# A change to a kernel

A Trainium2 kernel in raw Bass. Each change is traced through the code before it is run; then its result is given, and at the end why.

## The inputs

From the reference program:

~~~python
D_MODEL = 2048
BATCH = 1
SEQ = 256
DEPTH = 1
DEC_BATCH = 8
DEC_SEQ = 8
PAST_LEN = 2048
PAGE_SIZE = 128
HEAD_DIM = 64
ATTN_WIDTH = D_MODEL // 2
N_HEADS_A = ATTN_WIDTH // HEAD_DIM
N_KV_HEADS = 4
GQA = N_HEADS_A // N_KV_HEADS
KV_WIDTH = N_KV_HEADS * HEAD_DIM
CMP_BLOCK = 32
CMP_STRIDE = 16
SEL_BLOCK = 64
SEL_TOPK = 16
WINDOW = 512
SEL_Q_BLOCK = 32
WIN_Q_BLOCK = 128
NUM_BUCKETS = 32
MAX_DISTANCE = 128
SSM_WIDTH = D_MODEL // 4
SSM_GROUP = 16
SSM_GROUPS = SSM_WIDTH // SSM_GROUP
SSM_STATE = 64
GMLP_WIDTH = D_MODEL // 4
GMLP_GROUPS = 4
GMLP_GROUP_DIM = GMLP_WIDTH // GMLP_GROUPS
CHUNK = 128
MIX_WIDTH = ATTN_WIDTH + SSM_WIDTH + GMLP_WIDTH
IN_SPLITS = (ATTN_WIDTH, 6 * KV_WIDTH, 3 * N_HEADS_A, SSM_WIDTH, GMLP_WIDTH, GMLP_WIDTH)
IN_WIDTH = ATTN_WIDTH + 6 * KV_WIDTH + 3 * N_HEADS_A + SSM_WIDTH + 2 * GMLP_WIDTH
MOE_GROUPS = 4
EXPERTS_PER_GROUP = 4
N_EXPERTS = MOE_GROUPS * EXPERTS_PER_GROUP
INNER_TOP_K = 2
D_EXPERT = D_MODEL // 4
EPS = 1e-6
~~~

The reference program's inputs, by name, type and shape:

~~~text
x_prompt: float32 [1, 256, 2048]
x_sample: float32 [8, 8, 2048]
cache_kv_cmp: float32 [160, 1, 128, 4, 2, 64]
cache_kv_sel: float32 [160, 1, 128, 4, 2, 64]
cache_kv_win: float32 [8, 1, 512, 4, 2, 64]
state_ssm_re: float32 [8, 1, 32, 64]
state_ssm_im: float32 [8, 1, 32, 64]
page_table: int32 [8, 16]
rel_bias: float32 [32, 16]
norm_mix: float32 [1, 2048]
w_in: float32 [1, 2048, 4144]
qk_norm: float32 [1, 4, 64]
cmp_pos: float32 [1, 2, 32, 64]
cmp_w1: float32 [1, 2, 2048, 64]
cmp_w2: float32 [1, 2, 64, 64]
ssm_a_re: float32 [1, 32, 64]
ssm_a_im: float32 [1, 32, 64]
ssm_log_dt: float32 [1, 32]
ssm_b_re: float32 [1, 32, 64, 16]
ssm_b_im: float32 [1, 32, 64, 16]
ssm_c_re: float32 [1, 32, 16, 64]
ssm_c_im: float32 [1, 32, 16, 64]
ssm_d: float32 [1, 512]
ssm_glu_w: float32 [1, 512, 512]
ssm_glu_b: float32 [1, 512]
gmlp_norm: float32 [1, 512]
gmlp_ws: float32 [1, 4, 128, 128]
gmlp_bs: float32 [1, 4, 128]
out_norm: float32 [1, 2048]
w_out: float32 [1, 2048, 2048]
norm_ffn: float32 [1, 2048]
router_group_w: float32 [1, 2048, 4]
router_group_b: float32 [1, 4]
router_expert_w: float32 [1, 4, 2048, 4]
router_expert_b: float32 [1, 4, 4]
expert_w1: float32 [1, 16, 2048, 512]
expert_w3: float32 [1, 16, 2048, 512]
expert_w2: float32 [1, 16, 512, 2048]
~~~

## The kernel

This version passes the check below. Parts that the changes do not touch are left out, as marked.

~~~python
from contextlib import ExitStack
import numpy as np
import concourse.bass as bass
from concourse import mybir
F32 = mybir.dt.float32
F32R = mybir.dt.float32r
I32 = mybir.dt.int32
ALU = mybir.AluOpType
ACT = mybir.ActivationFunctionType
AX_X = mybir.AxisListType.X
P = 128
D = 2048
KT = D // P
SEQ, NB, NS = 256, 8, 8
NTS = NB * NS
T = SEQ + NTS
# ... lines 17 to 21 left out
HD, NQ, NKV, G = 64, 16, 4, 4
AW, KVW = 1024, 256
WIN = 512
SELB, TOPK = 64, 16
NBLK = (PAST + NS + SELB - 1) // SELB
NC_S = (PAST - 32) // 16 + 1
NC_P = (SEQ - 32) // 16 + 1
IN_W = 4144
O_Q, O_KV, O_GATE, O_U, O_UG, O_VG = 0, 1024, 2560, 2608, 3120, 3632
SCALE = HD ** -0.5
EPS = 1e-6
NEG = -1e30
D0 = WIN + NS - 1
LB = D0 + SEQ
TRI = 3 * P - 1
# ... lines 37 to 43 left out
def constants():
# ... lines 45 to 79 left out
    at, off = {}, 0
    for k, a in c.items():
        pack[:a.shape[0], off:off + a.shape[1]] = a
        at[k] = (off, a.shape[0], a.shape[1])
# ... lines 84 to 93 left out
def view(ap, *dims):
    return bass.AP(ap.tensor, ap.offset, [list(ap.ap[0])] + [list(d) for d in dims])
def dram(ap, offset, *dims):
    return bass.AP(ap.tensor, offset, [list(d) for d in dims])
class Chain:
    def __init__(self, eng, sem, base=0):
        self.eng, self.sem, self.base, self.n = eng, sem, base, 0
# ... lines 101 to 104 left out
    def wait(self, n=None):
# ... lines 106 to 118 left out
def split_turned_act(act, jobs, tmp, sems, high_T):
    turned, stored, high, low = sems
# ... lines 121 to 125 left out
def split_turned_dve(dve, jobs, bank, tmp, gain, sems, high_T, low_T):
    turned, stored, high, low = sems
# ... lines 128 to 132 left out
    for n, (t, k0) in enumerate(jobs):
        r = ROWS[t]
        dve.wait_ge(turned, n + 1)
        if n >= 2:
            dve.wait_ge(low, n - 1)
        dve.tensor_tensor(tmp[n % 2][:, :, :r], view(bank(n), (P, 4), (1, r)), view(gain(k0), (1, 4), (0, r)), ALU.mult).then_inc(stored, 1)
# ... lines 139 to 141 left out
def phase_norm_in(nc, m, io):
    with ExitStack() as ctx:
# ... lines 144 to 149 left out
        rstd = ctx.enter_context(nc.sbuf_tensor("norm_rstd", [P, 3], F32))
        tps = ctx.enter_context(nc.psum_tensor("norm_tps", [P, 4, 512], F32))
        const_in, feat_in, gain_in = m.sem("const_in"), m.sem("feat_in"), m.sem("gain_in")
        x_in = [m.sem(f"x_in{t}") for t in range(3)]
        eps_set, feat_turned, feat_ready = m.sem("eps_set"), m.sem("feat_turned"), m.sem("feat_ready")
# ... lines 155 to 160 stand in the diff
        C = m.const
        @block.sync
        def _(sp):
            for t in range(3):
# ... lines 165 to 170 stand in the diff
                src = io[name]
                sp.dma_start(frow[o:o + rows, :], dram(src, 0, (P, rows), (1, P))).then_inc(feat_in, 16)
# ... lines 173 to 185 stand in the diff
                dve.reciprocal(rstd[:r, t:t + 1], rms[:r, t:t + 1]).then_inc(rstd_ready, 1)
                dve.wait_ge(rstd_ready, t + 1)
                dve.tensor_scalar(h[:r, t, :], x[:r, t, :], rstd[:r, t:t + 1], None, ALU.mult).then_inc(h_ready, 1)
            dve.wait_ge(feat_ready, 1)
# ... lines 190 to 192 left out
        def _(act):
            act.wait_ge(eps_set, 2)
            for t in range(3):
# ... lines 196 to 201 left out
                act.activation(rms[:r, t:t + 1], ssq[:r, t:t + 1], ACT.Sqrt, bias=m.eps[:r, :], scale=1.0 / D).then_inc(rms_ready, 1)
            split_turned_act(act, jobs, tmp, sems, m.hTh)
        @block.tensor
        def _(pe):
# ... lines 206 to 211 stand in the diff
                pe.wait_ge(h_ready, t + 1)
                if n >= 2:
                    pe.wait_ge(stored, n - 1)
# ... lines 215 to 218 left out
                mm.then_inc(turned, 1)
# ... lines 220 to 273 left out
def stream_act(act, z, copy_out):
# ... lines 275 to 278 left out
    act.sem_inc(z.used, 4)
# ... lines 280 to 285 left out
def phase_project(nc, m, io):
    with ExitStack() as ctx:
        acc = [[ctx.enter_context(nc.psum_tensor(f"proj_acc{c}{t}", [P, 512], F32)) for t in range(3)] for c in range(2)]
        highs = [ctx.enter_context(nc.sbuf_tensor(f"w_in_high{q}", [P, 4, PCH], F32)) for q in range(4)]
        lows = [ctx.enter_context(nc.sbuf_tensor(f"w_in_low{q}", [P, 4, PCH], F32)) for q in range(4)]
        free_v, free_a = m.sem("proj_acc_free_v"), m.sem("proj_acc_free_a")
        second = [ctx.enter_context(nc.sbuf_tensor(f"proj_second{c}", [NTS, PCH], F32)) for c in range(2)]
        z = Stream(m, "proj", NPCH // 2, PCH, io["w_in"], lambda k: m.hTh[:, k, :], lambda k: m.hTl[:, k, :], m.wslot, highs, lows, m.w_in_landed)
# ... lines 294 to 299 stand in the diff
        @block.gpsimd
# ... lines 301 to 306 left out
        def _(dve):
# ... lines 308 to 314 left out
            dve.sem_inc(free_v, 2)
            stream_dve(dve, z, copy_out)
        @block.scalar
        def _(act):
# ... lines 319 to 321 left out
            act.sem_inc(free_a, 2)
# ... lines 323 to 331 left out
def compress_weights(sp, m, io):
    for kv in range(2):
        for half in range(2):
            col = (half ^ kv) * HD
            sp.dma_start(m.w1[:, kv, :, col:col + HD],
                         dram(io["cmp_w1"], (kv * 2048 + half * 1024) * HD, (HD, P), (P * HD, 8), (1, HD))).then_inc(m.cmp_w_in, 16)
# ... lines 338 to 344 stand in the diff
class Sequence:
# ... lines 346 to 362 left out
def phase_compress(nc, m, io):
    kv_flat = NKV * 2 * HD
    with ExitStack() as ctx:
        sb = lambda n, sh: ctx.enter_context(nc.sbuf_tensor(n, sh, F32))
        psm = lambda n, sh: ctx.enter_context(nc.psum_tensor(n, sh, F32))
        xT, late, pre, gel = sb("cmp_xT", [P, 4 * 8 * P]), sb("cmp_late_half", [P, 512]), sb("cmp_pre", [P, 512]), sb("cmp_gelu", [P, 512])
        ksq, kinv = sb("cmp_ksq", [P, 2 * NC_S]), sb("cmp_kinv", [P, 2 * NC_S])
# ... lines 370 to 376 stand in the diff
        turned, stored_v, stored_a = n_("turned"), n_("stored_v"), n_("stored_a")
# ... lines 378 to 384 stand in the diff
        late_rows = (slice(HD, P), slice(0, HD))
        rows = (slice(0, HD), slice(HD, P))
        @block.sync
        def _(sp):
            for t in range(2):
                sp.dma_start(dram(io["p_kv_cmp"], t * P * kv_flat, (kv_flat, P), (1, kv_flat)),
# ... lines 391 to 404 stand in the diff
                sp.dma_start(view(m.cmp_pages[0][:, 0, r2 * HD:], (P, 8), (1, HD)),
                             dram(io["p_kv_cmp"], r2 * 512, (1024, P), (HD, 8), (1, HD))).then_inc(m.p_pages_in, 16)
        @block.gpsimd
        def _(pool):
            for b in range(1, NB):
                if b > 1:
                    pool.wait_ge(turned, seqs[b - 2].end)
                load_compress_pages(pool, m, io, b, 1)
        @block.tensor
        def _(pe):
# ... lines 415 to 418 left out
            def turn(q, kv):
                for g in range(q.tiles):
# ... lines 421 to 425 left out
                    mm.then_inc(turned, 1)
            def turn_heads(q, t):
                r = ROWS[t]
                pe.wait_ge(pairs_ready, t + 1)
                for g in range(4):
# ... lines 431 to 433 left out
                    mm.then_inc(turned, 1)
# ... lines 435 to 456 left out
                mm.then_inc(made, 1)
# ... lines 458 to 467 stand in the diff
                    half = (n // 8) ^ kv
# ... lines 469 to 475 stand in the diff
                    pe.wait_ge(m.p_pages_in, 32)
# ... lines 477 to 491 left out
        def store_turned(eng, copy, q, kv, me, sem):
            for g in range(q.tiles):
                n = q.first[kv] + g
                if n % 2 == me:
                    eng.wait_ge(turned, n + 1)
                    copy(xT[:, g * 512:(g + 1) * 512], tps[:, n % 4, :]).then_inc(sem, 1)
        def store_heads(eng, copy, q, t, me, sem):
            for g in range(4):
                n = q.heads + g
                if n % 2 == me:
                    eng.wait_ge(turned, n + 1)
                    copy(m.qkT[:, 3 * g:3 * g + 3, t * P:t * P + ROWS[t]], view(tps[:, n % 4, :], (P, 3), (1, ROWS[t]))).then_inc(sem, 1)
        @block.vector
        def _(dve):
# ... lines 506 to 526 left out
                dve.scalar_tensor_tensor(out=q.kc, in0=q.kc, scalar=gain, in1=kinv[:, :n], op0=ALU.mult, op1=ALU.mult).then_inc(k_step, 1)
            def head_squares(t):
# ... lines 529 to 536 stand in the diff
                dve.wait_ge(head_sum, t + 1)
            def head_pairs(t):
                r = ROWS[t]
                q = view(m.proj[:r, t, O_Q:], (HD, NQ), (1, HD))
# ... lines 541 to 546 left out
                if t:
                    dve.wait_ge(turned, seqs[HEADS_IN[t - 1]].heads + 4)
                for p in range(2):
                    v.mark(dve.tensor_tensor(view(hw[:r, 8 * p, :], (HD, 2), (2 * HD, G), (1, HD)),
                                             view(m.proj[:r, t, O_Q + p * 512:], (G * HD, 2), (HD, G), (1, HD)),
                                             view(m.qkg[:r, 0, :], (0, 2), (0, G), (1, HD)), ALU.mult))
# ... lines 553 to 560 stand in the diff
                store_turned(dve, dve.tensor_copy, q, 0, 0, stored_v)
                if s == 1:
# ... lines 563 to 630 left out
def phase_prompt_attention(nc, m, io):
    steps = [(t, h) for t in range(2) for h in range(NKV)]
    kv_flat = NKV * 2 * HD
# ... lines 634 to 640 stand in the diff
        pT, pTc = sb("pa_pT", [P, 4, 512]), sb("pa_pTc", [NC_P, 512])
        osw, oc = sb("pa_osw", [P, 2, G * HD]), sb("pa_oc", [P, G * HD])
        S = ctx.enter_context(nc.psum_tensor("pa_S", [P, 4, 512], F32))
        X = ctx.enter_context(nc.psum_tensor("pa_X", [P, 512], F32))
        tps = ctx.enter_context(nc.psum_tensor("pa_tps", [P, 2, 512], F32))
        O = ctx.enter_context(nc.psum_tensor("pa_O", [P, 512], F32))
        bias_tri = sb("pa_bias", [P, NQ, 2 * P])
        near = sb("bias_new_keys", [P, NS])
        qz = sb("pa_q_padded", [P, NQ, 2 * P])
        n_ = lambda n: m.sem("pa_" + n)
# ... lines 651 to 656 stand in the diff
            return [(0, 0)] + [(br, kt) for br in (1, 2) for kt in range(t + 1)]
        first = [0]
        for t, h in steps:
            first.append(first[-1] + len(groups(t)))
        @block.sync
        def _(sp):
            sp.wait_ge(m.rep_out, 16)
            sp.dma_start(bias_tri[:], dram(io["bias_rep"], P - 1, (NQ * TRI - 1, P), (TRI, NQ), (1, 2 * P))).then_inc(tri_in, 16)
            sp.dma_start(io["gate_rows"], m.proj[:NTS, 2, O_GATE:O_GATE + 48]).then_inc(gate_out, 16)
            for i in range(NS):
                to = slice(i, P, NS)
                sp.dma_start(m.bias_win[to, :], dram(io["bias_rows"], NS - 1 - i, (LB, NQ), (1, WIN))).then_inc(bias_in, 16)
                sp.dma_start(near[to, :], dram(io["bias_rows"], D0 - i, (LB, NQ), (1, NS))).then_inc(bias_in, 16)
                sp.dma_start(m.bias_cmp[to, NC_S - 7:], dram(io["bias_rows"], D0 - 97 - i, (LB, NQ), (16, 7))).then_inc(bias_in, 16)
            sp.wait_ge(gate_out, 16)
            for i in range(NS):
                for br in range(3):
                    sp.dma_start(m.gate_s[i:P:NS, br, :],
                                 dram(io["gate_rows"], i * 48 + br * NQ, (1, NQ), (48 * NS, NB))).then_inc(gate_in, 16)
# ... lines 676 to 692 left out
        def _(pe):
            def score(i):
                t, h = steps[i]
# ... lines 696 to 713 stand in the diff
                    score(i + 1)
                pe.wait_ge(probs, i + 1)
                for j, (br, kt) in enumerate(groups(t)):
                    n = first[i] + j
                    if n >= 2:
                        pe.wait_ge(stored, n - 1)
                    for g in range(G):
# ... lines 721 to 733 stand in the diff
                    for br in (1, 2):
                        for kt in range(t + 1):
                            v = O_KV + br * kv_flat + h * 2 * HD + HD
                            mm = pe.matmul(O[:, (br - 1) * 256 + g * HD:(br - 1) * 256 + (g + 1) * HD],
                                           pT[:, (br - 1) * 2 + kt, g * P:(g + 1) * P], m.proj[:, kt, v:v + HD],
# ... lines 739 to 741 left out
        def _(dve):
            v = Chain(dve, v_step)
            dve.wait_ge(q_zeroed, 1)
            for hh in range(2):
                rows = slice(hh * HD, hh * HD + HD)
                for p in range(2):
# ... lines 748 to 767 stand in the diff
                dve.wait_ge(neg_max, i + 1)
            logits_and_maxima(0)
            for i, (t, h) in enumerate(steps):
                if i + 1 < len(steps):
# ... lines 772 to 783 left out
                dve.tensor_tensor(o, oc[:], osw[:, 1, :], ALU.add).then_inc(o_read, 1)
                dve.wait_ge(o_read, i + 1)
# ... lines 786 to 790 left out
        def _(pool):
            pool.memset(qz[:], 0.0).then_inc(q_zeroed, 1)
        @block.scalar
        def _(act):
# ... lines 795 to 801 stand in the diff
                    for br in range(2):
                        c = 4 + br * G + g
                        e = act.activation(L[:, br, g, :nk], L[:, br, g, :nk], ACT.Exp, bias=nmx[i % 2][:, c:c + 1], accum_out=den[i % 2][:, c:c + 1])
                e.then_inc(probs, 1)
            exps(0)
            for i, (t, h) in enumerate(steps):
                nc_ = NC_P if t else 7
                for j, (br, kt) in enumerate(groups(t)):
                    n = first[i] + j
                    act.wait_ge(turned, n + 1)
                    if i:
                        act.wait_ge(pv, i)
                    if br:
                        act.copy(pT[:, (br - 1) * 2 + kt, :], tps[:, n % 2, :]).then_inc(stored, 1)
                    else:
                        act.copy(pTc[:nc_, :], tps[:nc_, n % 2, :]).then_inc(stored, 1)
# ... lines 818 to 823 left out
class Turned:
    def __init__(self, order, turned0, v0, a0):
        self.at, self.order = {}, order
# ... lines 827 to 833 left out
    def turned(self, name):
# ... lines 835 to 853 left out
def phase_sample_attention(nc, m, io):
    kv_flat = NKV * 2 * HD
    NK = PAST + NTS
    with ExitStack() as ctx:
        sb = lambda n, sh: ctx.enter_context(nc.sbuf_tensor(n, sh, F32))
# ... lines 859 to 862 left out
        Ls, Lw, Lc = sb("sel_logits", [P, NK]), sb("win_logits", [P, WIN + NTS]), sb("cmp_logits", [P, NC_S])
# ... lines 864 to 868 left out
        psm = lambda n, sh: ctx.enter_context(nc.psum_tensor(n, sh, F32))
        tps, S, X, O = psm("sa_tps", [P, 2, 512]), psm("sa_S", [P, 4, 512]), psm("sa_X", [P, 512]), psm("sa_O", [P, 512])
        n_ = lambda n: m.sem("sa_" + n)
        k_in, v_in, wk_in, wv_in = ((n_(x + "_in"), pool_in) for x, pool_in in zip(("sel_k", "sel_v", "win_k", "win_v"), m.pool_in))
        pages_used, wrows_used = n_("pages_used"), n_("wrows_used")
        q_ready, x_ready, turned, stored_v, stored_a = n_("q_ready"), n_("x_ready"), n_("turned"), n_("stored_v"), n_("stored_a")
# ... lines 875 to 881 left out
        stored = {"v": stored_v, "a": stored_a}
        STEP = len(SA_NOW + SA_NEXT + SA_LAST + SA_CMP)
        KEYS_AT = len(SA_NOW + SA_NEXT)
        def load(eng, half, b, kv, wrows, wsem, rows, sem, free=None):
# ... lines 886 to 896 left out
        def load_keys(eng, half, b, free=None):
# ... lines 898 to 1014 left out
        def copy_turned(eng, copy, g, name):
# ... lines 1016 to 1030 left out
            else:
                lo, w = int(name[1]) * 4, 3 if name == "p3" else 4
# ... lines 1033 to 1189 left out
    sb = lambda n, sh: scope.enter_context(nc.sbuf_tensor(n, sh, F32, side="right"))
# ... lines 1191 to 1205 left out
def phase_s5(nc, m, io):
    with ExitStack() as ctx:
        sb = lambda n, sh: ctx.enter_context(nc.sbuf_tensor(n, sh, F32))
        ldt, braw, craw, h0r, glu, in_done = m.s5_ldt, m.s5_b, m.s5_c, m.s5_h0, m.s5_glu, m.s5_in
# ... lines 1210 to 1223 left out
        tps = ctx.enter_context(nc.psum_tensor("s5_tps", [P, 4, 512], F32))
        yps = ctx.enter_context(nc.psum_tensor("s5_yps", [P, 4, 512], F32))
        n_ = lambda n: m.sem("s5_" + n)
        v_step, a_dt, v_arg, a_sin = n_("v_step"), n_("dt"), n_("arg"), n_("sin")
        bx_ready, turned, stored, x_made, x_stored = n_("bx_ready"), n_("turned"), n_("stored"), n_("x_made"), (n_("x_stored_v"), n_("x_stored_a"))
# ... lines 1229 to 1360 left out
        def _(dve):
# ... lines 1362 to 1429 left out
            while w < CH:
                lo = [pw[:, ri, :, :w] for ri in range(2)]
# ... lines 1432 to 1519 left out
def phase_gmlp(nc, m, io):
    with ExitStack() as ctx:
        sb = lambda n, sh: ctx.enter_context(nc.sbuf_tensor(n, sh, F32))
        ws, gain, in_done = m.gm_w, m.gm_gain, m.gm_in
# ... lines 1524 to 1526 left out
        tps = ctx.enter_context(nc.psum_tensor("gm_tps", [P, 512], F32))
        sps = ctx.enter_context(nc.psum_tensor("gm_sps", [NTS, 64], F32))
        mps = ctx.enter_context(nc.psum_tensor("gm_mix", [P, 3, 512], F32))
        n_ = lambda n: m.sem("gm_" + n)
        gelu, summed, rooted, vn, v_step = n_("gelu"), n_("summed"), n_("rooted"), n_("vn"), n_("v_step")
        turned, wT_ready, spread, wS_ready, mixed = n_("turned"), n_("wT_ready"), n_("spread"), n_("wS_ready"), n_("mixed")
# ... lines 1533 to 1603 left out
def phase_merge(nc, m, io):
    with ExitStack() as ctx:
        sb = lambda n, sh: ctx.enter_context(nc.sbuf_tensor(n, sh, F32))
        junk, ssq, rms, rstd = sb("mg_junk", [P, 1024]), sb("mg_ssq", [P, 6]), sb("mg_rms", [P, 6]), sb("mg_rstd", [P, 6])
        tps = ctx.enter_context(nc.psum_tensor("mg_tps", [P, 2, 512], F32))
        n_ = lambda n: m.sem("mg_" + n)
        summed, rooted, normed, turned, stored, v_step = n_("summed"), n_("rooted"), n_("normed"), n_("turned"), n_("stored"), n_("v_step")
# ... lines 1611 to 1679 left out
def phase_out(nc, m, io):
    NCH = D // 512
    with ExitStack() as ctx:
        sb = lambda n, sh: ctx.enter_context(nc.sbuf_tensor(n, sh, F32))
# ... lines 1684 to 1686 left out
        n_ = lambda n: m.sem("out_" + n)
        free_v, free_a, x_in, step = n_("acc_free_v"), n_("acc_free_a"), n_("x_in"), n_("v_step")
        summed, rooted, main = n_("summed"), n_("rooted"), n_("main_added")
        second = sb("out_second", [NTS, 512])
# ... lines 1691 to 1696 stand in the diff
        def _(sp):
            for t in range(3):
# ... lines 1699 to 1704 stand in the diff
                expert_piece(sp, m, io, 0, n)
# ... lines 1706 to 1709 left out
        def _(dve):
# ... lines 1711 to 1721 left out
            dve.sem_inc(free_v, 2)
# ... lines 1723 to 1732 left out
        def _(act):
# ... lines 1734 to 1737 left out
            act.sem_inc(free_a, 2)
            stream_act(act, z, copy_out)
            act.wait_ge(free_v, 2 + NCH)
            for t in range(3):
# ... lines 1742 to 1744 left out
                act.activation(rms[:r, t:t + 1], ssq[:r, t:t + 1], ACT.Sqrt, bias=m.eps[:r, :], scale=1.0 / D).then_inc(rooted, 1)
# ... lines 1746 to 1752 stand in the diff
        mg, eg, gs, gp = sb("rt_mg", [P, 3]), sb("rt_eg", [P, 3, 4]), sb("rt_gs", [P, 3]), sb("rt_gp", [P, 3])
# ... lines 1754 to 1758 left out
        tps = ctx.enter_context(nc.psum_tensor("rt_tps", [P, 2, 512], F32))
# ... lines 1760 to 1766 stand in the diff
        @block.sync
# ... lines 1768 to 1782 stand in the diff
                for k in range(KT):
                    mm = pe.matmul(lps[:r, t, :20], h2T[:, k, t * P:t * P + r], rw[:, k, :], start=(k == 0), stop=(k == KT - 1))
                mm.then_inc(logits, 1)
            pe.wait_ge(oh_ready, 1)
# ... lines 1787 to 1791 left out
            mm.then_inc(counted, 1)
# ... lines 1793 to 1801 left out
        def _(dve):
# ... lines 1803 to 1806 left out
            for n, (t, k0) in enumerate(jobs):
                dve.wait_ge(turned, n + 1)
# ... lines 1809 to 1891 left out
def phase_moe(nc, m, io):
    with ExitStack() as ctx:
        sb = lambda n, sh: ctx.enter_context(nc.sbuf_tensor(n, sh, F32))
# ... lines 1895 to 1901 left out
        X = m.proj[:, 0, D:2 * D]
# ... lines 1903 to 1905 left out
        n_ = lambda n: m.sem("ex_" + n)
        landed, w_high, w_low = m.ex_landed, m.ex_high, m.ex_low
        free, D_ready, D_turned, DT_ready, g_made, g_ready = n_("slot_free"), n_("D_ready"), n_("D_turned"), n_("DT_ready"), n_("g_made"), n_("g_ready")
# ... lines 1909 to 2080 left out
        def _(dve):
# ... lines 2082 to 2105 left out
            with dve.Fori(0, count(dve)) as w:
                dve.wait_ge(g_made, w + 1)
                dve.tensor_copy(gsl[:], B[:, 1, :NE]).then_inc(g_ready, 1)
                for n in range(CHUNKS):
# ... lines 2110 to 2121 left out
                    if mat == "w3" and n % 4 == 3:
                        dve.wait_ge(silu, w * NE + (e + 1))
                        dve.wait_ge(free, used("w3", e, w))
# ... lines 2125 to 2140 left out
def memory(nc, ctx):
    m = Memory()
    m.pack, at = constants()
    m.sem = nc.alloc_semaphore
    sb = lambda name, shape: ctx.enter_context(nc.sbuf_tensor(name, shape, F32))
    m.cpack = sb("cpack", list(m.pack.shape))
    def const(name):
# ... lines 2148 to 2153 stand in the diff
    m.qkg = sb("qk_gain", [P, 4, HD])
    m.qkcol = sb("qk_gain_col", [P, 4])
    m.ptab = ctx.enter_context(nc.sbuf_tensor("page_ids", [1, NB * NPG], I32))
    m.plan = ctx.enter_context(nc.sbuf_tensor("work_plan", [1, 8], I32))
    m.slot, m.gate4 = sb("token_slots", [P, 3, SLOTS]), sb("token_gates", [P, 3, NE])
    m.out_done, m.p_cmp_out, m.rep_out = m.sem("out_done"), m.sem("p_cmp_out"), m.sem("bias_rep_out")
# ... lines 2160 to 2174 left out
    m.sem = phase_sem
# ... lines 2176 to 2186 left out
    sb = lambda n: scope.enter_context(nc.sbuf_tensor(n, [P, 4, 512], F32, side="right"))
# ... lines 2188 to 2190 left out
        ctx.enter_context(nc.allow_non_contiguous_dma(reason="small tables, and diagonals of the bias row"))
        m = memory(nc, ctx)
        def sb(scope, name, shape):
            return scope.enter_context(nc.sbuf_tensor(name, shape, F32))
# ... lines 2195 to 2203 left out
            m.cmp_w_in, m.p_pages_in = m.sem("cmp_w_in"), m.sem("p_pages_in")
# ... lines 2205 to 2211 left out
            m.qkT = sb(s, "qkT", [P, 12, T])
            with ExitStack() as s2:
                m.kc_p, m.vc_p = sb(s2, "kc_p", [P, 2 * NC_P]), sb(s2, "vc_p", [NC_P, KVW])
# ... lines 2215 to 2239 left out
def kernel(**inputs):
# ... lines 2241 to 2245 left out
    io = {}
# ... lines 2247 to 2249 left out
        io[name] = nc.dram_tensor(name, shape, F32, kind="ExternalOutput").ap()
    io["bias_rows"] = nc.dram_tensor("bias_rows", (NQ, LB), F32).ap()
    io["bias_rep"] = nc.dram_tensor("bias_rep", (P, NQ, TRI), F32).ap()
# ... lines 2253 to 2258 left out
~~~

## The check

Each version is built for the chip and then run in the instruction-level simulator with its race detector on. The run must end, and the outputs must be finite and agree with the reference within bounds. A version can fail by a data race, a semaphore race, a deadlock, NaN or inf, wrong values, a read of memory that it has not written, or a refusal by the build. The simulator fills memory that was never written with NaN and refuses most reads of bytes that still belong to an earlier tile. The race detector takes semaphore waits and drains, with what follows from them, as order. Queue order serves between TensorE's matmuls and transposes, except in the row-tile case below; on another engine it does not order a compute instruction's write after an earlier compute instruction's read, whatever the distance. It also counts as data races, when nothing orders them, two engines on one PSUM bank and 32-partition quadrant, reads included; two matmuls from different row tiles of one tiling mode into one bank and quadrant; and two Pool instructions in which different Q7 cores both read or both write the same 16 partitions, the cores being counted from each operand's start partition. A wait on an engine's compute instruction covers its earlier compute instructions. Most reads of SBUF or PSUM bytes last written under another tensor's name are refused, padding included.

## Change 1, to the kernel above

~~~diff
--- before.py
+++ after.py
@@ -155,6 +155,8 @@
         rms_ready, rstd_ready, h_ready = m.sem("rms_ready"), m.sem("rstd_ready"), m.sem("h_ready")
         turned, stored, ssq_done = m.sem("hT_turned"), m.sem("hT_stored"), m.sem("ssq_done")
         sems = (turned, stored, m.sem("hT_high"), m.sem("hT_low"))
+        brow = ctx.enter_context(nc.sbuf_tensor("bias_row", [NQ, LB], F32))
+        tab_in, bias_done, brow_ready, bias_out = m.sem("tab_in"), m.sem("bias_done"), m.sem("brow_ready"), m.sem("bias_out")
         tmp = [ctx.enter_context(nc.sbuf_tensor(f"hT_tmp{u}", [P, 4, P], F32)) for u in range(2)]
         jobs = [(t, k0) for t in range(3) for k0 in (0, 4, 8, 12)]
         block = ctx.enter_context(nc.Block())
@@ -165,6 +167,7 @@
                 src = dram(io["x_prompt"], t * P * D, (D, P), (1, D)) if t < 2 else dram(io["x_sample"], 0, (D, NTS), (1, D))
                 sp.dma_start(x[:ROWS[t], t, :], src).then_inc(x_in[t], 16)
             sp.dma_start(m.cpack[:], io["cpack"]).then_inc(const_in, 16)
+            sp.dma_start(m.tab[:32, :], io["rel_bias"]).then_inc(tab_in, 16)
             sp.dma_start(m.ptab[:], dram(io["page_table"], 0, (NB * NPG, 1), (1, NB * NPG))).then_inc(gain_in, 16)
             for name, rows in FEAT:
                 o, _ = FEAT_AT[name]
@@ -173,13 +176,19 @@
             for q in range(4):
                 load_piece(sp, io["w_in"], PCH, m.wslot, m.w_in_landed, 0, q)
             sp.dma_start(m.qkg[:], dram(io["qk_norm"], 0, (0, P), (1, 4 * HD))).then_inc(gain_in, 16)
+            sp.wait_ge(brow_ready, 2)
+            sp.dma_start(io["bias_rows"], brow[:]).then_inc(bias_out, 16)
             sp.wait_ge(gain_in, 32)
+            sp.wait_ge(bias_out, 16)
         @block.vector
         def _(dve):
             dve.memset(m.eps[:], EPS).then_inc(eps_set, 1)
             dve.memset(m.tab[32:33, :], 1.0).then_inc(eps_set, 1)
             dve.wait_ge(feat_turned, 1)
             dve.tensor_copy(m.feat[:], tps[:, 0, :NFEAT]).then_inc(feat_ready, 1)
+            dve.wait_ge(bias_done, 1)
+            dve.tensor_copy(brow[:, :512], tps[:NQ, 3, :]).then_inc(brow_ready, 1)
+            dve.tensor_copy(brow[:, 512:], tps[:NQ, 0, P:P + LB - 512]).then_inc(brow_ready, 1)
             for t in range(3):
                 r = ROWS[t]
                 dve.wait_ge(rms_ready, t + 1)
@@ -206,6 +215,11 @@
             pe.wait_ge(const_in, 16)
             pe.wait_ge(feat_in, 16 * len(FEAT))
             pe.transpose(tps[:, 0, :NFEAT], frow[:], C("ident")[:NFEAT, :NFEAT]).then_inc(feat_turned, 1)
+            pe.wait_ge(tab_in, 16)
+            pe.wait_ge(eps_set, 2)
+            pe.wait_ge(feat_ready, 1)
+            pe.matmul(tps[:NQ, 3, :], m.tab[:], C("bias_onehot")[:, :512], start=True, stop=True)
+            pe.matmul(tps[:NQ, 0, P:P + LB - 512], m.tab[:], C("bias_onehot")[:, 512:], start=True, stop=True).then_inc(bias_done, 1)
             for n in range(12):
                 t, q = divmod(n, 4)
                 r = ROWS[t]
@@ -294,6 +308,7 @@
         block = ctx.enter_context(nc.Block())
         @block.sync
         def _(sp):
+            sp.dma_start(io["bias_rep"], dram(io["bias_rows"], D0 - 2 * P + 1, (0, P), (LB, NQ), (1, TRI))).then_inc(m.rep_out, 16)
             stream_load(sp, z)
             load_compress_pages(sp, m, io, 0, 0)
             compress_weights(sp, m, io)
@@ -338,7 +353,6 @@
     sp.dma_start(m.w2[:], dram(io["cmp_w2"], 0, (HD, P), (1, HD))).then_inc(m.cmp_w_in, 16)
     for hh in range(2):
         sp.dma_start(m.qkcol[hh * HD:hh * HD + HD, :], dram(io["qk_norm"], 0, (1, HD), (HD, 4))).then_inc(m.cmp_w_in, 16)
-    sp.dma_start(m.tab[:32, :], io["rel_bias"]).then_inc(m.cmp_w_in, 16)
 NH = NQ + 2 * NKV
 HEADS_IN = (3, 4, 5)
 PROMPT = NB
@@ -370,7 +384,6 @@
         posb = sb("cmp_posb", [P, 1])
         hw = sb("head_work", [P, NH, HD])
         ssq, rms, rstd = sb("head_ssq", [P, 3, NH]), sb("head_rms", [P, 3, NH]), sb("head_rstd", [P, 3, NH])
-        brow = view(hw[:NQ, 0, :], (1, LB))
         tps, zps, kps, vps = psm("cmp_tps", [P, 4, 512]), psm("cmp_zps", [P, 2, 512]), psm("cmp_kps", [P, 512]), psm("cmp_vps", [P, 512])
         n_ = lambda n: m.sem("cmp_" + n)
         pos_done, pos_ready = n_("pos_done"), n_("pos_ready")
@@ -378,7 +391,6 @@
         halves, moved, summed, gelu = n_("halves"), n_("moved"), n_("summed"), n_("gelu")
         made, k_stored, v_stored = n_("made"), n_("k_stored"), n_("v_stored")
         squared, sum_made, rooted, k_step = n_("squared"), n_("sum_made"), n_("rooted"), n_("k_step")
-        bias_done, brow_ready, bias_out = m.sem("bias_done"), m.sem("brow_ready"), m.sem("bias_out")
         head_sum, head_rooted, head_step, pairs_ready = m.sem("head_ssq_done"), m.sem("head_rms_done"), m.sem("head_v_step"), m.sem("head_pairs_ready")
         seqs = [Sequence(s, m) for s in range(NB + 1)]
         block = ctx.enter_context(nc.Block())
@@ -391,14 +403,9 @@
                              m.proj[:, t, O_KV:O_KV + kv_flat]).then_inc(m.p_cmp_out, 16)
             m.store(sp, dram(io["s_kv_cmp"], 0, (kv_flat, NTS), (1, kv_flat)), m.proj[:NTS, 2, O_KV:O_KV + kv_flat])
             load_compress_pages(sp, m, io, 1, 0)
-            sp.wait_ge(brow_ready, 1)
-            sp.dma_start(io["bias_rows"], brow).then_inc(bias_out, 16)
-            sp.wait_ge(bias_out, 16)
             for b in range(2, NB):
                 sp.wait_ge(turned, seqs[b - 2].end)
                 load_compress_pages(sp, m, io, b, 0)
-                if b == 4:
-                    sp.dma_start(io["bias_rep"], dram(io["bias_rows"], D0 - 2 * P + 1, (0, P), (LB, NQ), (1, TRI))).then_inc(m.rep_out, 16)
             sp.wait_ge(m.p_cmp_out, 32)
             sp.wait_ge(turned, seqs[NB - 2].end)
             for r2 in range(2):
@@ -458,10 +465,7 @@
             def key_sums(s, q):
                 pe.wait_ge(squared, s + 1)
                 pe.matmul(kps[:, :2 * q.blocks], m.const("half_ones"), ksq[:, :2 * q.blocks], start=True, stop=True).then_inc(sum_made, 1)
-            pe.wait_ge(m.cmp_w_in, 16 * 8)
-            for lo, hi in ((0, 512), (512, LB)):
-                mm = pe.matmul(zps[:NQ, lo // 512, :hi - lo], m.tab[:], m.const("bias_onehot")[:, lo:hi], start=True, stop=True)
-            mm.then_inc(bias_done, 1)
+            pe.wait_ge(m.cmp_w_in, 16 * 7)
             for kv in range(2):
                 for n in range(16):
                     col = FEAT_AT["cmp_pos"][0] + kv * 16 + n
@@ -469,7 +473,6 @@
                     mm = pe.matmul(kps[kv * HD:kv * HD + HD, 0:1], m.w1[:, kv, n % 8, half * HD:half * HD + HD],
                                    m.feat[:, col:col + 1], start=(n == 0), stop=(n == 15))
             mm.then_inc(pos_done, 1)
-            pe.wait_ge(brow_ready, 1)
             pe.wait_ge(pos_ready, 1)
             for s, q in enumerate(seqs):
                 if s == PROMPT:
@@ -529,8 +532,6 @@
                 r = ROWS[t]
                 q = m.proj[:r, t, O_Q:O_Q + AW]
                 k = view(m.proj[:r, t, O_KV + kv_flat:O_KV + kv_flat + 1], (kv_flat, 2), (2 * HD, NKV), (1, HD))
-                if t == 0:
-                    dve.wait_ge(bias_out, 16)
                 v.mark(dve.tensor_tensor(view(hw[:r, 0, :], (1, AW)), q, q, ALU.mult))
                 v.link(dve.tensor_tensor(view(hw[:r, NQ, :], (NKV * HD, 2), (HD, NKV), (1, HD)), k, k, ALU.mult))
                 dve.tensor_reduce(ssq[:r, t, :], hw[:r], AX_X, ALU.add).then_inc(head_sum, 1)
@@ -553,8 +554,6 @@
                 v.link(dve.tensor_tensor(view(hw[:r, NQ, :], (KVW, 2), (HD, NKV), (1, HD)), k, gain_k, ALU.mult))
                 v.link(dve.tensor_tensor(k, k, gain_k, ALU.mult))
                 dve.sem_inc(pairs_ready, 1)
-            dve.wait_ge(bias_done, 1)
-            dve.tensor_copy(brow, view(zps[:NQ, 0, :], (1, LB))).then_inc(brow_ready, 1)
             dve.wait_ge(pos_done, 1)
             dve.tensor_copy(posb[:], kps[:, 0:1]).then_inc(pos_ready, 1)
             for s, q in enumerate(seqs):
@@ -634,7 +633,7 @@
     with ExitStack() as ctx:
         sb = lambda n, sh: ctx.enter_context(nc.sbuf_tensor(n, sh, F32))
         lg = [sb(f"pa_logits{u}", [P, 2, G, 2 * P]) for u in range(2)]
-        lc = [sb(f"pa_logits_cmp{u}", [P, G, 16]) for u in range(2)]
+        lc = [sb(f"pa_logits_cmp{i}", [P, G, 16]) for i in range(len(steps))]
         mx, nmx = sb("pa_max", [P, 12]), [sb(f"pa_neg_max{u}", [P, 12]) for u in range(2)]
         den = [sb(f"pa_den{u}", [P, 12]) for u in range(2)]
         rden, ok, fac = sb("pa_rden", [P, 12]), sb("pa_any_key", [P, 4]), sb("pa_fac", [P, 12])
@@ -651,6 +650,7 @@
         q_zeroed, q_padded = n_("q_zeroed"), n_("q_padded")
         tri_in, bias_in, gate_out, gate_in = n_("tri_in"), n_("bias_in"), n_("gate_out"), n_("gate_in")
         logits, logits_read, neg_max, probs = n_("logits"), n_("logits_read"), n_("neg_max"), n_("probs")
+        cmp_scores, cmp_read = n_("cmp_scores"), n_("cmp_read")
         turned, stored, pv, o_read, v_step = n_("turned"), n_("stored"), n_("pv"), n_("o_read"), n_("v_step")
         block = ctx.enter_context(nc.Block())
         def groups(t):
@@ -696,18 +696,20 @@
                 p = h // 2
                 if i:
                     pe.wait_ge(logits_read, i)
-                if i > 1:
-                    pe.wait_ge(o_read, i - 1)
-                nc_ = NC_P if t else 7
                 for g in range(G):
                     q = qz[:, h * G + g, t * P:t * P + P]
                     for br in range(2):
-                        pe.matmul(S[:, br * 2 + g // 2, g % 2 * 256:g % 2 * 256 + (t + 1) * P], q,
-                                  m.qkT[:, 8 + br * 2 + p, :(t + 1) * P], start=True, stop=True)
-                    mm = pe.matmul(X[:, g * 16:g * 16 + nc_], q, m.kc_p[:, p * NC_P:p * NC_P + nc_], start=True, stop=True)
+                        mm = pe.matmul(S[:, br * 2 + g // 2, g % 2 * 256:g % 2 * 256 + (t + 1) * P], q,
+                                       m.qkT[:, 8 + br * 2 + p, :(t + 1) * P], start=True, stop=True)
                 mm.then_inc(logits, 1)
             pe.wait_ge(q_padded, 1)
             score(0)
+            for i, (t, h) in enumerate(steps):
+                nc_ = NC_P if t else 7
+                for g in range(G):
+                    mm = pe.matmul(X[:, i * 64 + g * 16:i * 64 + g * 16 + nc_], qz[:, h * G + g, t * P:t * P + P],
+                                   m.kc_p[:, h // 2 * NC_P:h // 2 * NC_P + nc_], start=True, stop=True)
+            mm.then_inc(cmp_scores, 1)
             for i, (t, h) in enumerate(steps):
                 nc_ = NC_P if t else 7
                 if i + 1 < len(steps):
@@ -721,13 +723,13 @@
                         if br:
                             mm = pe.transpose(tps[:, n % 2, g * P:(g + 1) * P], lg[i % 2][:, br - 1, g, kt * P:(kt + 1) * P], m.const("ident"))
                         else:
-                            mm = pe.transpose(tps[:nc_, n % 2, g * P:(g + 1) * P], lc[i % 2][:, g, :nc_], m.const("ident"))
+                            mm = pe.transpose(tps[:nc_, n % 2, g * P:(g + 1) * P], lc[i][:, g, :nc_], m.const("ident"))
                     mm.then_inc(turned, 1)
                 pe.wait_ge(stored, first[i + 1])
-                if i + 1 < len(steps):
-                    pe.wait_ge(logits_read, i + 2)
                 if i:
                     pe.wait_ge(o_read, i)
+                else:
+                    pe.wait_ge(cmp_read, len(steps))
                 for g in range(G):
                     pe.matmul(X[:, 256 + g * HD:256 + (g + 1) * HD], pTc[:nc_, g * P:(g + 1) * P],
                               m.vc_p[:nc_, h * HD:(h + 1) * HD], start=True, stop=True)
@@ -748,20 +750,27 @@
                     c = dve.tensor_copy(qz[rows, (2 * p + hh) * G:(2 * p + hh + 1) * G, :], m.qkT[rows, p * G:(p + 1) * G, :2 * P])
             c.then_inc(q_padded, 1)
             dve.wait_ge(tri_in, 16)
+            def cmp_logits():
+                dve.wait_ge(cmp_scores, 1)
+                for i, (t, h) in enumerate(steps):
+                    nc_ = NC_P if t else 7
+                    dve.scalar_tensor_tensor(out=lc[i][:, :, :nc_], in0=view(X[:, i * 64:], (16, G), (1, nc_)), scalar=SCALE,
+                                             in1=view(bias_tri[:, h * G, (1 - t) * P + 31:], (2 * P, G), (16, nc_)),
+                                             op0=ALU.mult, op1=ALU.add).then_inc(cmp_read, 1)
+                dve.wait_ge(cmp_read, len(steps))
             def logits_and_maxima(i):
                 t, h = steps[i]
                 nk, nc_ = (t + 1) * P, NC_P if t else 7
-                L, Lc = lg[i % 2], lc[i % 2]
+                L, Lc = lg[i % 2], lc[i]
                 tri = bias_tri[:, h * G, (1 - t) * P:]
                 dve.wait_ge(logits, i + 1)
                 for br in range(2):
                     v.mark(dve.scalar_tensor_tensor(out=view(L[:, br, 0, :], (2 * P, G), (1, nk)), in0=view(S[:, br * 2, :], (256, G), (1, nk)),
                                                     scalar=SCALE, in1=view(tri, (2 * P, G), (1, nk)), op0=ALU.mult, op1=ALU.add))
-                dve.scalar_tensor_tensor(out=Lc[:, :, :nc_], in0=view(X[:], (16, G), (1, nc_)), scalar=SCALE,
-                                         in1=view(bias_tri[:, h * G, (1 - t) * P + 31:], (2 * P, G), (16, nc_)),
-                                         op0=ALU.mult, op1=ALU.add).then_inc(logits_read, 1)
                 v.wait()
-                dve.wait_ge(logits_read, i + 1)
+                dve.sem_inc(logits_read, 1)
+                if i == 0:
+                    cmp_logits()
                 v.mark(dve.tensor_reduce(mx[:, 4:12], view(L[:, 0, 0, :], (2 * P, 2 * G), (1, nk)), AX_X, ALU.max))
                 v.link(dve.tensor_reduce(mx[:, 0:4], Lc[:, :, :nc_], AX_X, ALU.max))
                 dve.tensor_scalar(nmx[i % 2][:], mx[:], -1.0, None, ALU.mult).then_inc(neg_max, 1)
@@ -795,7 +804,7 @@
             def exps(i):
                 t, h = steps[i]
                 nk, nc_ = (t + 1) * P, NC_P if t else 7
-                L, Lc = lg[i % 2], lc[i % 2]
+                L, Lc = lg[i % 2], lc[i]
                 act.wait_ge(neg_max, i + 1)
                 for g in range(G):
                     act.activation(Lc[:, g, :nc_], Lc[:, g, :nc_], ACT.Exp, bias=nmx[i % 2][:, g:g + 1], accum_out=den[i % 2][:, g:g + 1])
@@ -1691,6 +1700,7 @@
         z = Stream(m, "out", NCH // 2, 512, io["w_out"], lambda k: cat(m.agTh, m.ssmTh, k), lambda k: cat(m.agTl, m.ssmTl, k), m.ring, m.high, m.low, m.w_out_landed)
         gain_in = n_("gain_in")
         m.ex_landed = [m.sem(f"ex_landed{s}") for s in range(RING)]
+        m.rt_in = m.sem("rt_in")
         m.ex_high, m.ex_low = m.sem("ex_w_high"), m.sem("ex_w_low")
         block = ctx.enter_context(nc.Block())
         @block.sync
@@ -1699,6 +1709,11 @@
                 src = dram(io["x_prompt"], t * P * D, (D, P), (1, D)) if t < 2 else dram(io["x_sample"], 0, (D, NTS), (1, D))
                 sp.dma_start(m.x1[:ROWS[t], t, :], src).then_inc(x_in, 16)
             sp.dma_start(gain[:], dram(io["norm_ffn"], 0, (0, P), (1, D))).then_inc(gain_in, 16)
+            sp.dma_start(m.rt_w[:, :, :4], dram(io["router_group_w"], 0, (4, P), (P * 4, KT), (1, 4))).then_inc(m.rt_in, 16)
+            for g in range(4):
+                sp.dma_start(m.rt_w[:, :, 4 + 4 * g:8 + 4 * g], dram(io["router_expert_w"], g * D * 4, (4, P), (P * 4, KT), (1, 4))).then_inc(m.rt_in, 16)
+            sp.dma_start(m.rt_b[:, :4], dram(io["router_group_b"], 0, (0, P), (1, 4))).then_inc(m.rt_in, 16)
+            sp.dma_start(m.rt_b[:, 4:], dram(io["router_expert_b"], 0, (0, P), (1, 16))).then_inc(m.rt_in, 16)
             stream_load(sp, z)
             for n in range(RING):
                 sp.wait_ge(z.low, 4 * NCH - 3 + n)
@@ -1746,7 +1761,7 @@
 def phase_route(nc, m, io):
     with ExitStack() as ctx:
         sb = lambda n, sh: ctx.enter_context(nc.sbuf_tensor(n, sh, F32))
-        h2T, rw, rb = sb("rt_h2T", [P, KT, T]), sb("rt_w", [P, KT, 20]), sb("rt_b", [P, 20])
+        h2T, rw, rb = sb("rt_h2T", [P, KT, T]), m.rt_w, m.rt_b
         lg, le = sb("rt_lg", [P, 3, 4]), sb("rt_le", [P, 12, 4])
         c1, c2 = sb("rt_c1", [P, 12, 4, 4]), sb("rt_c2", [P, 12, 4, 4])
         rk, oh, sel = sb("rt_rank", [P, 12, 4]), sb("rt_onehot", [P, 3, 4]), sb("rt_sel", [P, 12, 4])
@@ -1760,7 +1775,7 @@
         lps = ctx.enter_context(nc.psum_tensor("rt_lps", [P, 3, 512], F32))
         pps = ctx.enter_context(nc.psum_tensor("rt_pps", [P, 64], F32))
         n_ = lambda n: m.sem("rt_" + n)
-        in_done, turned, stored, logits, oh_ready, counted = n_("in"), n_("turned"), n_("stored"), n_("logits"), n_("oh_ready"), n_("counted")
+        turned, stored, logits, oh_ready, counted = n_("turned"), n_("stored"), n_("logits"), n_("oh_ready"), n_("counted")
         sub_done, exps, v_step = n_("sub_done"), n_("exps"), n_("v_step")
         jobs = [(t, k0) for t in range(3) for k0 in (0, 4, 8, 12)]
         block = ctx.enter_context(nc.Block())
@@ -1768,15 +1783,10 @@
         def _(sp):
             for t in range(3):
                 sp.dma_start(dram(io["h2_rows"], t * P * D, (D, ROWS[t]), (1, D)), m.h2[:ROWS[t], t, :]).then_inc(m.h2_out, 16)
-            sp.dma_start(rw[:, :, :4], dram(io["router_group_w"], 0, (4, P), (P * 4, KT), (1, 4))).then_inc(in_done, 16)
-            for g in range(4):
-                sp.dma_start(rw[:, :, 4 + 4 * g:8 + 4 * g], dram(io["router_expert_w"], g * D * 4, (4, P), (P * 4, KT), (1, 4))).then_inc(in_done, 16)
-            sp.dma_start(rb[:, :4], dram(io["router_group_b"], 0, (0, P), (1, 4))).then_inc(in_done, 16)
-            sp.dma_start(rb[:, 4:], dram(io["router_expert_b"], 0, (0, P), (1, 16))).then_inc(in_done, 16)
         @block.tensor
         def _(pe):
             turn_with_gain_pe(pe, m, lambda t, k: m.h2[:ROWS[t], t, k * P:(k + 1) * P], tps, jobs, lambda e, n: None, turned, stored)
-            pe.wait_ge(in_done, 16 * 7)
+            pe.wait_ge(m.rt_in, 16 * 7)
             for t in range(3):
                 r = ROWS[t]
                 pe.wait_ge(stored, 4 * t + 4)
@@ -2148,6 +2158,8 @@
         off, rows, cols = at[name]
         return m.cpack[:rows, off:off + cols]
     m.const = const
+    free = at["bias_onehot"][0]
+    m.rt_w, m.rt_b = view(m.cpack[:, free:], (20, KT), (1, 20)), m.cpack[:, free + 20 * KT:free + 20 * KT + 20]
     m.feat = sb("feat", [P, NFEAT])
     m.eps = sb("eps", [P, 1])
     m.tab = sb("rel_table", [33, NQ])
~~~

### Trace

1. Hunks in order.
- norm_in setup: SBUF `brow` [16, 775] and semaphores `tab_in`, `bias_done`, `brow_ready`, `bias_out`.
- norm_in SP: loads `m.tab[:32]`; later stores `brow` to `bias_rows`.
- norm_in DVE: two copies out of `tps` banks 3 and 0.
- norm_in PE: two bias matmuls into those banks.
- project SP: the `bias_rep` DMA, which increments `m.rep_out`.
- compress_weights: the `m.tab` DMA leaves `m.cmp_w_in`.
- compress: `brow` view, its semaphores, matmuls, copy and waits go; the count becomes `16 * 7`.
- prompt attention: `lc` grows from 2 to 8 tiles; `cmp_scores`, `cmp_read` are new; all compressed scores go into bank X at once; waits on `o_read` and `logits_read` go; `logits_read` moves to a `sem_inc`.
- phase_out: `m.rt_in`; seven router DMAs.
- route: `rw`, `rb` become `m.rt_w`, `m.rt_b`; `in_done` goes.
- memory: `m.rt_w`, `m.rt_b` are views of `cpack` from `bias_onehot`'s column.

2. norm_in, shapes. LB = 512 + 8 - 1 + 256 = 775. The second matmul has 775 - 512 = 263 columns, placed at 128 to 390 of bank 0, below 512. The first fills 512 columns of bank 3. Each lies within one bank. Stationary `m.tab[:]` is [33, 16], so the output has 16 partitions, matching `tps[:NQ, ...]`.

Does anyone leave a row of `m.tab` unwritten? Rows 0 to 31 come from the DMA (`tab_in` 16), row 32 from the memset (`eps_set` 2). PE waits for both, and `const_in` 16 stands earlier for the one-hot.

3. norm_in, bank 0. The feature transpose sits in columns below NFEAT, and DVE reads it with `tensor_copy(m.feat[:], ...)`. Could the bias matmul collide with that read? `pe.wait_ge(feat_ready, 1)` comes before both matmuls, so no.

Could the turning transposes for n = 0, or n = 3, strike bank 0 or 3 while DVE copies `brow`? PE first does `pe.wait_ge(h_ready, t + 1)`. The first `h_ready` comes from DVE's `tensor_scalar` for t = 0, later in DVE's program than both copies, and a wait on an engine's compute instruction covers its earlier compute instructions. So every turning job starts with both copies finished, whatever bank it uses.

4. norm_in, cycles. DVE: memsets, `feat_turned`, `feat_ready`, then `bias_done`. PE needs `tab_in` and `const_in` (SP DMAs issued before any new SP wait), `eps_set` 2 and `feat_ready` 1, both given by DVE before it waits for `bias_done`. SP reaches `brow_ready` 2 after all its loads have been issued. DVE's two copies give exactly 2. No cycle. `gain_in` stays at two DMAs, 32.

The store reads `brow` only after both copies, and SP waits `bias_out` 16 before the phase ends, so leaving the scope does not free live bytes.

5. `bias_rep` in project: SP issues the read of `bias_rows` after its own wait on `bias_out` 16, which is the completion the Trainium skill's DMA page demands between dependent DMAs. The source starts at 519 - 256 + 1 = 264 and runs to 264 + 383 = 647, within 775. Consumer: `sp.wait_ge(m.rep_out, 16)` in prompt attention; one DMA of 16 feeds it. The old issue at b == 4 is gone, so there is no second increment. The later direct reads of `bias_rows` on SP follow that same `bias_out` wait.

6. compress. DMAs on `cmp_w_in`: four `w1`, one `w2`, two `qkcol` = 7; the wait is `16 * 7`. Removed waits: `pe.wait_ge(brow_ready, 1)` protected `zps`, into which the bias no longer goes; `dve.wait_ge(bias_out, 16)` protected `hw`, which `brow` no longer aliases; SP's pair went with the store. `posb` still has `pos_done` and `pos_ready`. Further waits on `cmp_w_in` in left-out lines cannot be judged.

7. Prompt attention, X. Steps number 2 × 4 = 8. Scores go to `i * 64 + g * 16`: i = 0 at 0 to 63, i = 3 at 192 to 255, i = 7 at 448 up to 448 + 48 + 14 = 510. They fit, yet i = 4 to 7 share columns 256 to 511 with PV. Does PV(0) overwrite scores not yet read? For i = 0, `pe.wait_ge(cmp_read, len(steps))` waits for all eight DVE reads. For i ≥ 1, `pe.wait_ge(o_read, i)` covers the read of PV(i-1). Every matmul is `start=True, stop=True`, so a cleared bit costs no sum, though the zero region is the whole bank as the Trainium skill's PSUM page states.

Bank conflict: while DVE runs `cmp_logits`, PE may run score(1), which now writes S only. X is untouched until the `cmp_read` wait. That replaces the dropped `logits_read, i + 2`.

8. Score without `o_read`. score(i) writes S; the last readers are the two `v.mark` operations of step i-1. `v.wait()` precedes `dve.sem_inc(logits_read, 1)`, so the increment follows their completion and is not a bare sequencer signal ahead of running work. score(1) needs 1, score(7) needs 7; each step gives one.

Did the dropped wait also protect `lg`? DVE writes `lg[i % 2]` after `logits` i + 1, from score(i), issued in PE iteration i-1 after the transposes of i-2. For i = 2: score(2) follows transposes(0), themselves behind `probs` 1. `nmx[0]` is protected by the same chain, since exps(0) precedes `probs` 1.

9. `lc`. `cmp_logits` writes all eight tiles in step 0 and waits `cmp_read` 8 before `tensor_reduce(mx[:, 0:4], Lc...)`. Step 0 writes 7 columns per head and reads `:nc_` = 7; step 4 writes 15 and reads 15, so no unwritten column is met. ACT's in-place exponent waits `neg_max` i + 1, a later DVE instruction. PE transposes `lc[i]` after `probs` i + 1. Nothing reuses a tile. `scalar_tensor_tensor` has one PSUM input and one SBUF input, which is legal. `bias_tri` was awaited by `tri_in` 16; index 31 + 16 × 14 = 255 at t = 1 and 128 + 31 + 96 = 255 at t = 0, both in the row.

Deadlock at step 0: DVE raises `logits_read` before `cmp_logits`, while PE issues the X matmuls before score(1)'s wait. Neither blocks the other.

10. Router views. `bias_onehot` owns 775 columns of `cpack`; the views take 320 + 20 = 340, so they end inside it. `ident` and other constants are separate columns, since packing advances by width. The last printed reader of `bias_onehot` is the norm_in matmul, ordered to SP through `bias_done`, `brow_ready` and `bias_out`. The bytes stay under the name `cpack`. Columns 0:4 and 4:20 of both views are all written by 1 + 4 + 2 = 7 DMAs, and PE waits `16 * 7`. DVE's use of `rb` is left out; printed lines show only that PE's `logits` follow `rt_in`. `m.rt_in` is created in phase_out and used later, in the same way as `m.ex_landed`. The left-out body of `phase_sem` is not guessed at.

11. Space: `brow` adds 3100 bytes per partition in norm_in, six tiles add 6 × 256 = 1536 in prompt attention, and route gives back 1360. The totals cannot be formed from printed lines.

12. Weighing: no fault was followed to a failure. The riskiest access is the eight-step score block in X sharing columns with PV; `pe.wait_ge(cmp_read, len(steps))` closes it. Next is the `cpack` reuse, closed by the `bias_out` chain. What remains is space and unseen uses of removed names. The forecast is a pass.

Verdict before the run: it passes the check (chance of passing: 86 in 100).

### Result

The version passed the check. It also gave the right result on a Trainium2 chip.

## Why change 1 passed

A near version failed with a data race:

~~~text
PsumBankConflict: PSUM bank conflict (core 0): DVE READ(norm_tps) and the earlier PE WRITE(norm_tps) both use PSUM bank 0, partitions 0-31, and nothing orders them: the earlier instruction is PE instruction #3 and engine DVE is only synchronized with PE instructions through #1.
Prior Instruction I-205 :  PE Matmult out=[dt.float32@norm_tps_set+128:[[2048, 16], [1, 263]]] in=[dt.float32@cpack_set+768:[[2565, 33], [1, 263]], dt.float32@rel_table_set:[[16, 33], [1, 16]]] start_tensor_calc=True stop_tensor_calc=True tile_size=(64, 32) tile_position=(0, 0)  update:S[bias_done]++1
[cut]
~~~

From that version to this one (the hunks that bear on the fault; 7 others are left out):

~~~diff
--- before.py
+++ after.py
@@ -218,4 +218,5 @@
             pe.wait_ge(tab_in, 16)
             pe.wait_ge(eps_set, 2)
+            pe.wait_ge(feat_ready, 1)
             pe.matmul(tps[:NQ, 3, :], m.tab[:], C("bias_onehot")[:, :512], start=True, stop=True)
             pe.matmul(tps[:NQ, 0, P:P + LB - 512], m.tab[:], C("bias_onehot")[:, 512:], start=True, stop=True).then_inc(bias_done, 1)
~~~

The place most easily broken is bank 0 of `norm_tps`. `dve.tensor_copy(m.feat[:], tps[:, 0, :NFEAT])` reads it while PE's second bias matmul writes `tps[:NQ, 0, P:P + LB - 512]` in the same bank. The columns differ, but that does not help: the PSUM page and the message both judge by bank and 32-partition quadrant, here partitions 0-31.

The hunk adds `pe.wait_ge(feat_ready, 1)` ahead of the matmuls. DVE raises `feat_ready` on completion of that copy, so the write cannot overlap the read.

The near version lacks this line. Its other waits do not order the pair: `tab_in` is a DMA, and `eps_set` 2 is raised by DVE memsets before the copy. The message names the write exactly: `norm_tps_set+128`, 16 partitions, 263 columns, PE instruction #3. The read is likely the feature copy, since DVE is synchronized "through #1", which fits the transpose behind `dve.wait_ge(feat_turned, 1)`; the later `brow` copies wait for `bias_done`, raised by #3. The kernel before the change put the bias into `zps`, so no such write stood there.

The PSUM page reports an overlap of this kind as a hardware error on trn2, so the missing wait would likely harm a chip; no chip run of that version is shown.

The trace in hindsight. The forecast was right, and step 3 decided it: it named the feature copy against the bias matmul in bank 0 and closed it with `pe.wait_ge(feat_ready, 1)`. One slip, harmless: step 5 says the source "runs to 264 + 383 = 647"; the last index read is 264 + 382 = 646, still inside 775. The other numbers recount correctly, among them 263 columns, 510, 255, 7 DMAs, and 3100, 1536 and 1360 bytes. Step 8 leans on the left-out body of `wait` in `Chain`. Steps 6, 10 and 11 admit left-out uses, of `cmp_w_in`, `rb` and space; the pass settles those doubts for the build and simulator.

To carry over. When a matmul is moved into a PSUM bank that another engine is still reading, check for a wait on that reader's completion before the write; disjoint columns do not separate them within one bank and 32-partition quadrant.
